# A change to a kernel

A Trainium2 kernel in raw Bass. Each change is traced through the code before it is run; then its result is given, and at the end why.

## The inputs

From the reference program:

~~~python
D_MODEL = 1024
BATCH = 1
SEQ = 512
DEPTH = 1
CONV_WIDTH = D_MODEL
CONV_SIZE = 31
SSM_WIDTH = D_MODEL // 2
SSM_GROUP = 16
SSM_GROUPS = SSM_WIDTH // SSM_GROUP
SSM_STATE = 64
DT_MIN = 0.001
DT_MAX = 0.1
RMS_EPS = 1e-6
LN_EPS = 1e-5
IN_SPLITS = (2 * CONV_WIDTH, CONV_WIDTH, SSM_WIDTH, SSM_WIDTH, D_MODEL, D_MODEL)
IN_WIDTH = sum(IN_SPLITS)
IN_OFFSETS = [int(v) for v in np.cumsum(IN_SPLITS)[:-1]]
DEPTH_2 = 2
N_EVEN = (DEPTH_2 + 1) // 2
N_ODD = DEPTH_2 // 2
NORM_EPS = 1e-6
D_FF = 2816
CONV_WIDTH_2 = D_MODEL // 2
CONV_GROUPS = 8
CONV_TAPS = 3
RWKV_WIDTH = D_MODEL - CONV_WIDTH_2
RWKV_HEAD = 64
RWKV_HEADS = RWKV_WIDTH // RWKV_HEAD
DECAY_RANK = 32
ICLR_RANK = 32
GATE_RANK = 96
RWKV_GN_EPS = 64e-5
RWKV_SHIFT_COLS = 3 * RWKV_WIDTH + DECAY_RANK + ICLR_RANK + GATE_RANK
EVEN_IN = 3 * CONV_WIDTH_2 + RWKV_SHIFT_COLS
MLA_HEADS = 8
Q_RANK = 384
KV_RANK = 256
NOPE_DIM = 128
ROPE_DIM = 64
V_DIM = 128
QK_DIM = NOPE_DIM + ROPE_DIM
ROPE_THETA = 10000.0
def setup_inputs(seed=0):
    out = dict(first_inputs(seed))
    for name, value in second_inputs(seed + 1).items():
        if name != "x":
            out[name + "_2"] = value
    return out
def setup_inputs(seed=0):
    import zlib
    import numpy as np
    out = dict(_drawn_inputs(seed))
    spreads = {}
    factors = {'conv_ln_bias': 3.199,
     'ssm_lambda_re': 8.0,
     'ssm_b_re': 2.859,
     'ssm_b_im': 2.893,
     'ssm_c_re': 2.885,
     'ssm_c_im': 2.822,
     'b_ssm_glu': 8.0,
     'rwkv_w_up_2': 4.399,
     'rwkv_a0_2': 5.451,
     'rwkv_k_k_2': 5.859,
     'rwkv_k_a_2': 8.0,
     'rwkv_ln_w_2': 8.0,
     'rwkv_ln_b_2': 8.0,
     'mla_q_a_norm_2': 8.0,
     'mla_kv_a_norm_2': 8.0,
     'mla_q_norm_2': 8.0,
     'mla_k_norm_2': 8.0}
    for name, (base, spread) in spreads.items():
        noise = np.random.default_rng([zlib.crc32(name.encode()), seed]).standard_normal(out[name].shape)
        drawn = base * np.exp(spread * noise) if base else spread * noise
        out[name] = __import__('jax').numpy.asarray(drawn.astype(out[name].dtype))
    for name, factor in factors.items():
        out[name] = (out[name] * factor).astype(out[name].dtype)
    return out
~~~

## The kernel

This version passes the check below. Parts that the changes do not touch are left out, as marked.

~~~python
import math
from contextlib import ExitStack, contextmanager
import numpy as np
import concourse.bass as bass
from concourse import mybir
F32 = mybir.dt.float32
F32R = mybir.dt.float32r
I32 = mybir.dt.int32
ALU = mybir.AluOpType
ACT = mybir.ActivationFunctionType
AX = mybir.AxisListType.X
P = 128
T = 512
# ... lines 14 to 21 left out
CHUNK = 64
NCH = T // CHUNK
TT = T // P
HT = T // 2
GU = FT // 2
GU_UNITS = FT
# ... lines 28 to 46 left out
def build(nc, IN, const_small, const_mask, OUT):
    ctx = ExitStack()
    with ctx:
        base0 = (nc.sbuf_base + 63) // 64 * 64
        end0 = nc.sbuf_usable_end
        class Map:
            def __init__(self, at):
                self.at = at
            def put(self, name, shape, dt=F32):
                t = nc.alloc_sbuf_tensor_at(name, shape, dt, offset=self.at)
                n = 4
                for s in shape[1:]:
                    n *= s
                self.at += (n + 63) // 64 * 64
                assert self.at <= end0, (name, self.at, end0)
                return t
            def place(self, r, step=256):
                self.at += (r - self.at) % step
                return self.at
        def sem(name):
            return ctx.enter_context(nc.semaphore(name))
# ... lines 68 to 82 left out
        hH_at = m.place(ring_at)
# ... lines 84 to 88 left out
        banks = ctx.enter_context(nc.psum_tensor("bank", [P, 8, T], F32))
        bank = [banks[:, i, :] for i in range(8)]
        dve_step, act_step, pool_step = sem("dve_step"), sem("act_step"), sem("pool_step")
        dve_sent, act_sent, pool_sent = Sent(), Sent(), Sent()
# ... lines 93 to 104 left out
        COL, at = {}, 0
# ... lines 106 to 388 left out
        PRODUCT = {"P1": (0, "A11", 0), "P2": (1, "A12", 1), "P6": (2, "N2", 0), "P5": (3, "S1", 2), "P7": (4, "S3", 0),
# ... lines 390 to 392 left out
        PART_OF = (0, 0, 1, 1, 1, 2, 2)
# ... lines 394 to 461 left out
        def gu_hi(act, n, part):
# ... lines 463 to 466 left out
            else:
                act.wait_ge(gu_sum, sum_done(n, 1 + part))
# ... lines 469 to 474 left out
        def gu_lo(v_, n, part):
# ... lines 476 to 479 left out
            v_.wait_ge(gu_hi_ready, part_no(n, part))
# ... lines 481 to 515 left out
        def ffn_sp(sp, e):
            for c in range(2):
                n0 = GU_UNITS * e + GU * c
                U = U_F[e] + FFN_HALF * c
# ... lines 520 to 524 left out
                sp.wait_ge(gu_done, all_done(n0 + 9))
# ... lines 526 to 529 left out
        def ffn_pool(pool, e):
# ... lines 531 to 539 left out
            for c in range(2):
                n0 = GU_UNITS * e + GU * c
                U = U_F[e] + FFN_HALF * c
# ... lines 543 to 550 left out
        def ffn_act(act, e):
            s = nc.scalar
            def copy(n, name):
                b_ = gu_bank(n, 2 if name == "p5" else 0)
                act.wait_ge(gu_done, product_no(n, COPY_AFTER[name]))
                if name == "g2":
                    act.wait_ge(act_ready, ACT0 + n)
                    s.activation(gate_t[:, HT:T], b_[:, 0:HT], ACT.Identity).then_inc(gu_copied, 1)
# ... lines 559 to 564 left out
                s.activation(gu_copy_to(n, name), b_[:, 0:HT], ACT.Identity).then_inc(gu_copied, 1)
# ... lines 566 to 588 left out
            for c in range(2):
                n0 = GU_UNITS * e + GU * c
                U = U_F[e] + FFN_HALF * c
# ... lines 592 to 686 left out
        def ffn_dve(v, e):
# ... lines 688 to 723 left out
            for c in range(2):
                n0 = GU_UNITS * e + GU * c
                U = U_F[e] + FFN_HALF * c
# ... lines 727 to 801 left out
                for j in range(DT):
                    if j:
                        x_tile(j - 1)
                    b_ = bank_of(U + 2 * j)[:, :]
                    v.wait_ge(unit_done, U + 2 * j + 2)
                    V.tensor_tensor(b_, b_, R[:, :], ALU.mult).then_inc(dve_step, 1)
                    v.wait_ge(dve_step, dve_sent(dve_step))
                    V.scalar_tensor_tensor(xT[:, j, :], b_, 0.5, xT[:, j, :], ALU.mult, ALU.add).then_inc(group_read, 1)
# ... lines 810 to 824 left out
        def gu_product(pe, n, name, first, last=True):
            block, operand, which = PRODUCT[name]
            part = PART_OF[block]
# ... lines 828 to 831 left out
            pe.wait_ge(gu_hi_ready, part_no(n, part))
# ... lines 833 to 837 left out
            def low(k):
                if sums is not None:
                    pe.wait_ge(*(turned_lo_wait if operand == "S3" else state_lo_wait)(e, k))
# ... lines 841 to 850 left out
            pe.wait_ge(gu_lo_ready, part_no(n, part))
# ... lines 852 to 921 left out
        def ffn_pe(pe, e):
            norm_at[e] = norm_no["pe"]
            for c in range(2):
                n0 = GU_UNITS * e + GU * c
                U = U_F[e] + FFN_HALF * c
# ... lines 927 to 948 left out
                last = n0 + 9
                pe.wait_ge(gu_copied, copy_no(last, "g2"))
                pe.wait_ge(gu_gate, GATE0 + counted(last + 1, 0, 1))
                pe.wait_ge(gu_up, counted(last + 1, 0, 2))
# ... lines 953 to 1117 left out
        def first_pool(pool):
# ... lines 1119 to 1121 left out
            for t_ in (Bblk[0], Bblk[1], CT[0], CT[1]):
                last = g.memset(t_[:, :, :, :], 0.0)
            last.then_inc(zeroed, 1)
            pool.wait_ge(zeroed, pool_sent(zeroed))
            def phases(i):
                p_ = i % 3
                pool.wait_ge(mats_ready, 2)
                g.tensor_tensor(ph_sin[p_][:, :], tidx[:, :], phase[:, i:i + 1].to_broadcast([P, T]), ALU.mult).then_inc(ph_ready, 1)
# ... lines 1130 to 1187 left out
        def first_act(act):
# ... lines 1189 to 1215 left out
            def tables(i):
# ... lines 1217 to 1219 left out
                turned = act_sent(act_step)
                s.activation(sinT[p_][:, :], ph_sin[p_][:, :], ACT.Sin, scale=TURN_TO_RAD / TURN).then_inc(tab_ready, 1)
                act.wait_ge(act_step, turned)
# ... lines 1223 to 1344 left out
        def first_dve(v):
# ... lines 1346 to 1449 left out
            g_, b_ = COL["glu_b"], COL["glu_b"] + 4
            v.wait_ge(setup_ps, PAR23_PS)
            V.tensor_copy(par[:, pre_.stop:g_], bank[7][:, pre_.stop - 2 * P:g_ - 2 * P]).then_inc(setup_rd, 1)
            V.tensor_scalar(par[:, g_:b_], bank[7][:, g_ - 2 * P:b_ - 2 * P], 0.5, None, M).then_inc(setup_rd, 1)
            V.tensor_copy(par[:, b_:NPAR], bank[7][:, b_ - 2 * P:NPAR - 2 * P]).then_inc(setup_rd, 1)
# ... lines 1455 to 1620 left out
        def first_pe(pe):
# ... lines 1622 to 1735 left out
            def group_sum(b_, j, src):
                r_ = slice(32 * (j % 4), 32 * (j % 4) + 32)
                return mm(bank[b_][r_, :], ones[:, 0:32], src, start=j < 4, stop=j >= DT - 4)
# ... lines 1739 to 1793 left out
        a = Map(ARENA)
        yc = a.put("yc", [P, 4, T])
        rT = a.put("rT", [P, 4, T])
        kT_at = a.at
        kT = a.put("kT", [P, 4, T])
# ... lines 1799 to 1806 stand in the diff
        Sm = a.put("Sm", [P, 2, T])
        b_w_at = a.at
# ... lines 1809 to 1815 stand in the diff
        z25 = a.put("z25", [P, T])
        pad = a.put("pad", [P, T + 8])
        masks = a.put("masks", [P, 10, CHUNK])
        lora_g = a.put("lora_g", [P, T])
        a_w = a.put("a_w", [P, 4, T])
        wend = a.put("wend", [P, 4, NCH])
        v_tok = a.put("v_tok", [P, 4, T])
        b = Map(hH_at)
        Grb = b.put("Grb", [P, 2, T])
        Grk = b.put("Grk", [P, 2, T])
        Nl = b.put("Nl", [P, 2, T])
        M1 = b.put("M1", [P, 2, T])
        Xm = b.put("Xm", [P, 2, T])
# ... lines 1829 to 1834 stand in the diff
        b = Map(prep2_at)
        q_ += [b.put(f"prep{k}", [P, T]) for k in range(16, 20)]
        mixH = Map(kT_at).put("mixH", [P, DT, T], F32R)
        mixL = Map(b_w_at).put("mixL", [P, DT, T], F32R)
        ld_mask, MASKS_LOADED = ld_ssm, 96 + 64
        rw = {nm: sem("rw_" + nm) for nm in (
            "shifted", "rk_w", "rate", "vt_ps", "vt_rd", "z_act", "lr_ps", "sig_act", "csum", "exp_act", "kk_dve", "kk_sq", "kk_ps", "kk_max",
            "kk_root", "prep", "bon_in", "bon_ps", "bon_out", "tr_ps", "tr_rd", "gr_ps", "gr_rd", "nt_rd", "hv_ps", "hv_rd",
            "dinit", "nl", "m1_ps", "m1_rd", "d_ps", "d_rd", "xz_ps", "x_rd", "z_rd", "ft_ps", "ft_rd",
            "e_rd", "pt_ps", "pt_rd", "q_ps", "q_rd", "ch_ps", "ch_rd", "yi_ps", "gn_dve",
            "gn_act", "gn_ps", "g_ps", "done", "seen")}
        E_LEVELS = 5
        def d_no(w, lv, e_):
            both = lv < E_LEVELS - 1
            return w * (4 * E_LEVELS - 2) + 4 * lv + (2 if both else 1) * e_
        def d_read(w, lv, kind, e_):
            both = lv < E_LEVELS - 1
            return w * (4 * E_LEVELS - 2) + 4 * lv + (2 if both and kind == "dt" else 0) + e_ + 1
# ... lines 1853 to 1856 left out
        GRAMS = ["nt", "nt2", "dm", "h", "rb", "rk"]
        OTHER_HALF = ("nt2", "dm")
        MASKED = ["dm", "h", "rb", "rk"]
        def gr_no(w, kind):
            return 6 * w + GRAMS.index(kind) + 1
# ... lines 1862 to 1868 stand in the diff
                return bank[6 + i]
            if w == 0 and name in ("nt", "rb"):
                return bank[4 + i]
            if name == "nt2":
                return bank[2 + i]
# ... lines 1874 to 1878 left out
        def part(c):
            return slice(64 * c, 64 * c + 64)
        def mask_b(k):
            return masks[:, k:k + 1, :].to_broadcast([P, NCH, CHUNK])
        def m4(ap2):
            return ap2.rearrange("p (m c) -> p m c", m=4)
        def b8(ap2):
            return ap2.rearrange("p (g c) -> p g c", c=CHUNK)
        def jm(ap2):
            return ap2.rearrange("p (j m c) -> p j m c", j=2, c=CHUNK)
        def chunks_of(x, w, c):
            return x[:, 2 * w:2 * w + 2, :].rearrange("p j (m c t) -> p j m c t", c=2, t=CHUNK)[:, :, :, c, :]
        def chunk_at(x, jj, c):
            return x[:, c % 2, part(4 * jj + c // 2)]
        def chunk_half(x, jj, c, e_):
            return x[part(e_), c % 2, part(4 * jj + c // 2)]
# ... lines 1895 to 1900 left out
        def even_pool(pool):
# ... lines 1902 to 1908 left out
            for c in range(15):
                split_lo(pool, U_EC - 3 + c)
                if c >= 2 and c % 3 == 2 and c < 14:
# ... lines 1912 to 1916 left out
                    g.tensor_tensor(Q(9), rT[:, J, :], kT[:, J, :], ALU.mult).then_inc(pool_step, 1)
# ... lines 1918 to 1920 left out
                elif c >= 3 and c % 3 == 0:
# ... lines 1922 to 1924 left out
                    g.tensor_tensor(rT[:, J, :], rT[:, J, :], Q(3), ALU.mult).then_inc(rw["rk_w"], 1)
# ... lines 1926 to 1928 left out
            for w in range(2):
                for lv in range(E_LEVELS):
                    for jj in range(2):
                        if lv == 0:
                            pool.wait_ge(rw["nt_rd"], 2 * w + jj + 1)
                        n_ = 2 * E_LEVELS * w + 2 * lv + jj
                        if n_ >= 2:
                            pool.wait_ge(rw["m1_ps"], n_ - 1)
                        g.tensor_tensor(b8(Nl[:, jj, :]), b8(NT[:, jj, :]), mask_b(1 + lv), ALU.mult).then_inc(rw["nl"], 1)
            for u in range(U_EO + 2, U_F[1]):
                split_lo(pool, u)
        def even_act(act):
            s = nc.scalar
            act.wait_ge(unit_done, U_EI)
            act.dma_start(masks[:, :, :], const_mask[:, 0:10 * CHUNK].rearrange("p (k c) -> p k c", c=CHUNK)).then_inc(ld_mask, 16)
# ... lines 1944 to 1962 left out
            def values_out(J):
                act.wait_ge(rw["vt_ps"], J + 1)
                s.activation(v_tok[:, J, :], bank[7][:, :], ACT.Copy).then_inc(rw["vt_rd"], 1)
# ... lines 1966 to 1990 left out
            def operand_out(w, name):
                for jj in range(2):
                    src = op_bank(name, jj, w)[:, :]
                    if name == "nt2":
                        act.wait_ge(rw["gr_ps"], gr_no(w, "nt2"))
                        s.activation(NT[:, jj, :], src, ACT.Copy).then_inc(rw["nt_rd"], 1)
                    elif name == "hv":
                        act.wait_ge(rw["hv_ps"], 2 * w + jj + 1)
                        s.activation(hv[:, jj, :], src, ACT.Copy).then_inc(rw["hv_rd"], 1)
                    elif name in ("b", "k", "a"):
                        i = TURNS[w].index(name)
                        act.wait_ge(rw["tr_ps"], 6 * w + 2 * i + jj + 1)
                        s.activation({"b": b_tok, "k": k_tok, "a": a_tok}[name][:, jj, :], src, ACT.Copy).then_inc(rw["tr_rd"], 1)
            def mix_hi(j, src):
                s.activation(mixH[:, j, :], src, ACT.Identity).then_inc(h_hi2, 1)
            def group_squares(w):
                for jj in range(2):
                    act.wait_ge(rw["gn_dve"], 4 * w + jj + 1)
                    s.activation(tmp[1 + jj][:, :], rT[:, 2 * w + jj, :], ACT.Square).then_inc(rw["gn_act"], 1)
# ... lines 2010 to 2017 left out
            def group_gates(w):
                for jj in range(2):
                    act.wait_ge(rw["g_ps"], 2 * w + jj + 1)
                    s.activation(tmp[1 + jj][:, :], gate_bank(w, jj)[:, :], ACT.Copy).then_inc(rw["gn_act"], 1)
            def group_affine(w, jj):
                j = 2 * w + jj
                act.wait_ge(rw["gn_dve"], 4 * w + 2 + jj + 1)
                s.activation(rT[:, j, :], rT[:, j, :], ACT.Identity, scale=pc("ln_w", j), bias=pc("ln_b", j)).then_inc(rw["gn_act"], 1)
            for name in ("nt2", "b", "a"):
                operand_out(0, name)
            for w in range(2):
                for lv in range(E_LEVELS):
                    for jj in range(2):
                        n_ = 2 * E_LEVELS * w + 2 * lv + jj
                        act.wait_ge(rw["m1_ps"], n_ + 1)
                        s.activation(M1[:, jj, :], bank[jj][:, :], ACT.Copy).then_inc(rw["m1_rd"], 1)
                    if w == 0:
                        for name in LEVEL_FILL[lv]:
                            operand_out(0, name)
                        continue
                    if lv == 0:
                        group_squares(0)
                        act.wait_ge(rw["gr_ps"], gr_no(1, "rk"))
                        act.wait_ge(rw["tr_ps"], 12)
                    elif lv == 1:
                        group_logs(0)
                    elif lv == 2:
                        group_roots(0)
                    elif lv == 4:
                        group_gates(0)
                        for jj in range(2):
                            group_affine(0, jj)
# ... lines 2050 to 2057 stand in the diff
                            operand_out(1, name)
            for j in range(2):
                act.wait_ge(rw["done"], j + 1)
                mix_hi(4 + j, rT[:, j, :])
            split_hi(act, U_EO + 2)
# ... lines 2063 to 2071 left out
            mix_hi(6, rT[:, 2, :])
            split_hi(act, U_EO + 5)
            act.wait_ge(rw["done"], 4)
            mix_hi(7, rT[:, 3, :])
# ... lines 2076 to 2088 left out
        def even_dve(v):
# ... lines 2090 to 2095 left out
            V.memset(tmp[5][:, :].rearrange("p (c t) -> p c t", t=CHUNK)[:, :, 0:1], 0.0).then_inc(dve_step, 1)
# ... lines 2097 to 2105 left out
            def shift_in(n_):
                dst = ((rT, kT, vT)[n_ // 4][:, n_ % 4, :] if n_ < 12 else (z24, z25)[n_ - 12][:, :])
# ... lines 2108 to 2120 left out
            for J in range(5):
# ... lines 2122 to 2163 left out
                if J < 4:
                    v.wait_ge(rw["exp_act"], 3 * J + 3)
                    V.tensor_copy(wend[:, J, :], Q(3).rearrange("p (c t) -> p c t", t=CHUNK)[:, :, CHUNK - 1]).then_inc(dve_step, 1)
# ... lines 2167 to 2170 left out
                    V.scalar_tensor_tensor(a_w[:, J, :], Q(6), -1.0, Q(5), M, M).then_inc(dve_step, 1)
# ... lines 2172 to 2182 left out
            def last_conv(n_):
# ... lines 2184 to 2188 left out
                    V.scalar_tensor_tensor(tmp[2][:, :], pad[:, 1:1 + T], pc("ecw", 7), tmp[2][:, :], M, A).then_inc(dve_step, 1)
                elif n_ == 3:
                    V.scalar_tensor_tensor(tmp[2][:, :], pad[:, 2:2 + T], pc("ecw", 11), tmp[2][:, :], M, A).then_inc(dve_step, 1)
                else:
                    V.tensor_tensor(yc[:, 3, :], tmp[2][:, :], tmp[3][:, :], M).then_inc(dve_step, 1)
# ... lines 2194 to 2199 stand in the diff
                V.tensor_tensor(b8(dst[:, jj, :]), b8(op_bank(name, jj, w)[:, :]), mask_b(k), M).then_inc(rw["gr_rd"], 1)
                v.wait_ge(rw["gr_rd"], dve_sent(rw["gr_rd"]))
            def inverse_start(w):
                for jj in range(2):
                    dt_ = b8(DTm[:, jj, :])
                    v.wait_ge(rw["gr_ps"], gr_no(w, "nt"))
                    V.tensor_tensor(dt_, b8(op_bank("nt", jj, w)[:, :]), mask_b(0), M).then_inc(dve_step, 1)
                    v.wait_ge(dve_step, dve_sent(dve_step))
                    V.tensor_tensor(dt_, dt_, eye_b, A).then_inc(rw["dinit"], 1)
                    dve_sent(rw["dinit"])
            def operand_out(w, name):
                if name == "nt":
                    inverse_start(w)
                for jj in range(2):
                    if name in MASKED:
                        masked_out(w, name, jj)
                    if name == "dm":
                        d_ = b8(Dm[:, jj, :])
                        V.tensor_tensor(d_, d_, eye_b, A).then_inc(rw["dinit"], 1)
                        v.wait_ge(rw["dinit"], dve_sent(rw["dinit"]))
            def group_center(w):
                for jj in range(2):
                    y_ = rT[:, 2 * w + jj, :]
# ... lines 2223 to 2225 left out
            def group_scale(w, jj):
                y_ = rT[:, 2 * w + jj, :]
# ... lines 2228 to 2230 left out
            def group_finish(w, jj):
                y_ = rT[:, 2 * w + jj, :]
# ... lines 2233 to 2240 left out
            for name in ("nt", "dm", "h", "rb"):
                operand_out(0, name)
            for w in range(2):
# ... lines 2244 to 2246 left out
                for lv in range(E_LEVELS):
                    if lv < E_LEVELS - 1:
                        for jj in range(2):
                            v.wait_ge(rw["d_ps"], d_no(w, lv, jj) + 1)
                            V.tensor_tensor(Dm[:, jj, :], bank[4 + jj][:, :], Dm[:, jj, :], A).then_inc(rw["d_rd"], 1)
                            dve_sent(rw["d_rd"])
                    for jj in range(2):
# ... lines 2254 to 2260 stand in the diff
                    if w and lv < 4:
                        lo_out(lv, yc[:, lv, :])
                    if w and lv == 3:
# ... lines 2264 to 2288 stand in the diff
                        V.scalar_tensor_tensor(Sm[:, jj, part(c + 1)], bank[4 + jj][:, part(c)], wend[:, J(jj), c:c + 1],
                                               chunk_at(Qm, jj, c), M, A).then_inc(rw["ch_rd"], 1)
                        dve_sent(rw["ch_rd"])
                    if w == 0:
                        for name in OPERAND_FILL[c - 1]:
                            operand_out(1, name)
                    elif c == 1:
                        for j in range(2):
                            lo_out(4 + j, rT[:, j, :])
                for c in range(2):
                    v.wait_ge(rw["yi_ps"], 2 * w + c + 1)
                    V.tensor_copy(chunks_of(rT, w, c), jm(bank[6 + c][:, :])).then_inc(rw["e_rd"], 1)
# ... lines 2301 to 2304 left out
            for jj in range(2):
                group_finish(1, jj)
                lo_out(6 + jj, rT[:, 2 + jj, :])
# ... lines 2308 to 2325 left out
        def even_pe(pe):
# ... lines 2327 to 2368 left out
            LEFT = {"nt": b_w, "nt2": b_w, "dm": a_w, "h": kT, "rb": b_w, "rk": kT}
            RIGHT = {"nt": a_w, "nt2": a_w, "dm": b_w, "h": a_w, "rb": rT, "rk": rT}
            def operand(w, name):
                for jj in range(2):
# ... lines 2373 to 2382 left out
                    elif name == "k":
                        pe.wait_ge(rw["gr_rd"], masked_no(w, "dm", jj))
# ... lines 2385 to 2390 left out
                    elif name == "hv":
                        if w == 0:
                            pe.wait_ge(rw["tr_rd"], 4 + jj + 1)
                        pe.wait_ge(rw["gr_rd"], masked_no(w, "h", jj))
                    elif name == "rb" and w == 0:
                        pe.wait_ge(rw["dinit"], dt_init(0, jj))
                    elif name == "rk" and w == 0:
                        pe.wait_ge(rw["hv_rd"], jj + 1)
                    elif name == "rb":
                        pe.wait_ge(rw["hv_rd"], 2 * w + jj + 1)
                    elif name == "rk":
                        pe.wait_ge(rw["gr_rd"], masked_no(w, "rb", jj))
                    if name in ("b", "k", "a"):
                        arr = {"b": b_w, "k": kT, "a": a_w}[name]
# ... lines 2405 to 2407 left out
                    elif name == "hv":
                        blocks(out, lambda c, g_: st(Hm, c, jj, g_), lambda c, g_: tk(v_tok, c, jj, g_, 2 * w), rw["hv_ps"])
                if name in GRAMS:
                    for J in range(2 * w, 2 * w + 2):
                        for m_ in range(TT):
                            for e_, c in ((0, 0), (1, 1), (0, 1), (1, 0)):
                                t_ = part(2 * m_ + c)
                                half = part(1 - c if name in OTHER_HALF else c)
                                ins = mm(op_bank(name, e_, w)[half, part(4 * (J % 2) + m_)], LEFT[name][part(e_), J, t_], RIGHT[name][part(e_), J, t_],
                                         start=True, stop=True)
                    ins.then_inc(rw["gr_ps"], 1)
            def st(x, c, e_, g_):
                return x[part(c), e_, part(g_)]
            def tk(x, c, e_, g_, first=0):
                return x[part(c), first + g_ // 4, part(2 * (g_ % 4) + e_)]
            def blocks(out, lhs, rhs, done):
                for g_ in range(NCH):
                    for c in range(2):
                        ins = mm(out[part(c), part(g_)], lhs(c, g_), rhs(c, g_), start=True, stop=True)
                ins.then_inc(done, 1)
            def inverse_sides(e_):
                for g_ in range(NCH):
                    for c in range(2):
                        ins = mm(bank[e_][part(c), part(g_)], st(Nl, 1 - c, e_, g_), st(Dm, 1 - c, e_, g_), start=True, stop=True)
                ins.then_inc(rw["m1_ps"], 1)
            def inverse_grow(e_, both):
                for g_ in range(NCH):
                    if both:
                        for c in range(2):
                            ins_d = mm(bank[4 + e_][part(1 - c), part(g_)], st(DTm, c, e_, g_), st(M1, c, e_, g_), start=True, stop=True)
                    for c in range(2):
                        ins = mm(bank[6 + e_][part(c), part(g_)], st(M1, c, e_, g_), st(DTm, c, e_, g_), start=True, stop=True)
# ... lines 2440 to 2442 left out
            def turned(first, pairs, done, stop=True):
                for g_ in range(NCH):
                    for n_, (lhs, rhs) in enumerate(pairs):
                        for c, e_ in ((0, 0), (1, 1), (0, 1), (1, 0)):
                            ins = mm(bank[first + c][part(e_), part(g_)], lhs(c, e_, g_), rhs(c, e_, g_),
                                     start=n_ == 0 and (stop or g_ == 0), stop=stop and n_ == len(pairs) - 1)
                ins.then_inc(done, 1)
            def group_means(w):
                for jj in range(2):
                    pe.wait_ge(rw["e_rd"], 2 * w + 2)
                    mm(gn_bank(w, jj)[:, :], bones[:, :], rT[:, 2 * w + jj, :], start=True, stop=True).then_inc(rw["gn_ps"], 1)
# ... lines 2454 to 2458 left out
                for jj in range(2):
                    if w == 0:
                        pe.wait_ge(rw["gn_act"], 2 + jj + 1)
                    c_ = slice(P * (2 * w + jj), P * (2 * w + jj) + P)
                    mm(gate_bank(w, jj)[:, :], lora_g[:, c_], z25[:, :], start=True, stop=True).then_inc(rw["g_ps"], 1)
# ... lines 2464 to 2469 stand in the diff
                    if first:
                        pe.wait_ge(rw["dinit"], d_init(w, e_))
                        pe.wait_ge(rw["tr_rd"], 6 * w + (4 if w else 2) + e_ + 1)
                    else:
                        pe.wait_ge(rw["d_rd"], w * (4 * E_LEVELS - 2) + 4 * (lv - 1) + e_ + 1)
                        if looped:
                            pe.sem_inc(rw["seen"])
                    inverse_sides(e_)
                if between:
                    between()
                for e_ in range(2):
                    pe.wait_ge(rw["m1_rd"], 2 * E_LEVELS * w + 2 * lv + e_ + 1)
                    if first:
                        pe.wait_ge(rw["dinit"], dt_init(w, e_))
                        if w:
                            pe.wait_ge(rw["e_rd"], e_ + 1)
                        else:
                            pe.wait_ge(rw["gr_rd"], masked_no(0, "rb", e_))
                    else:
                        pe.wait_ge(rw["d_rd"], w * (4 * E_LEVELS - 2) + 4 * (lv - 1) + 2 + e_ + 1)
                        if looped:
                            pe.sem_inc(rw["seen"])
# ... lines 2492 to 2500 stand in the diff
                with pe.Fori(1, FULL) as lv:
                    level(1, lv, looped=True)
                level(1, FULL, last=True, between=lambda: group_gate(0))
            for w in range(2):
                J = lambda jj: 2 * w + jj
                if w == 0:
                    levels_first_half()
# ... lines 2508 to 2523 stand in the diff
                vt = lambda c, e_, g_: tk(v_tok, c, e_, g_, 2 * w)
# ... lines 2525 to 2535 stand in the diff
                def from_state(c, jj):
                    for e_ in range(2):
                        ins = mm(bank[6 + c % 2][part(e_), part(4 * jj + c // 2)], state(c, jj, e_), a_w[part(e_), J(jj), part(c)],
                                 start=False, stop=c >= 6 and jj == 1)
                    return ins
                for c in range(1, 7):
                    for jj in range(2):
                        if c == 1:
                            pe.wait_ge(rw["pt_rd"], 2 * w + 2)
                            pe.wait_ge(rw["q_rd"], 2 * w + 1)
                        else:
                            pe.wait_ge(rw["ch_rd"], 12 * w + 2 * (c - 2) + jj + 1)
                        for e_ in range(2):
# ... lines 2549 to 2556 stand in the diff
                        ins.then_inc(rw["yi_ps"], 1)
                    if w == 0:
                        for name in OPERAND_FILL[c - 1]:
                            operand(1, name)
                for jj in range(2):
# ... lines 2562 to 2579 left out
        a = Map(ARENA)
        vv = a.put("v_rows", [P, TT, D])
        odd_at = a.at
# ... lines 2583 to 2585 left out
        kp_at = a.at
        kp = a.put("k_rope", [P, AH_, T])
        q2 = a.put("q_rope_other_half", [P, 4, 2, P])
        oH = Map(odd_at).put("o_hi", [P, AH_, T], F32R)
        oL = Map(odd_at + (AH_ + 4) * 4 * T).put("o_lo", [P, AH_, T], F32R)
# ... lines 2591 to 2602 left out
        prob_at = a.at
        prob = [a.put(f"prob{i}", [P, TRI[TT]]) for i in range(2)]
        probT = [a.put(f"probT{i}", [P, TRI[TT]]) for i in range(2)]
        b = Map(prob_at)
        cc = b.put("c_all", [P, 6, T])
        wv = b.put("w_v", [P, 2, D])
        assert b.at <= a.at, (b.at, a.at)
        prob_end = a.at
        b = Map(odd_at + 4 * 4 * 4 * T)
        pos_i = b.put("pos_i", [P, T], I32)
        b = Map(odd_at + 24 * 4 * T)
        rt = [b.put(f"rope_t{i}", [P, T]) for i in range(4)]
        b = Map(hH_at)
        cqH = b.put("cq_hi", [P, 3, T], F32R)
        cqL = b.put("cq_lo", [P, 3, T], F32R)
        b = Map(kp_at)
        cvH = b.put("cv_hi", [P, 2, T], F32R)
        cvL = b.put("cv_lo", [P, 2, T], F32R)
        assert b.at <= odd_at + 24 * 4 * T
        b = Map(prob_end)
# ... lines 2623 to 2625 left out
        mla = {nm: sem("mla_" + nm) for nm in (
            "sel", "angle", "table", "c_sq", "c_ps", "c_root", "c_norm", "c_hi", "c_lo", "pe_gain",
            "side_ps", "side_rd", "sq", "ss_mm", "qs_rd", "qs_ps", "q_root", "k_root", "q_scale", "rk",
# ... lines 2629 to 2651 left out
        def odd_act(act):
            s = nc.scalar
            act.wait_ge(unit_done, U_OI)
            act.dma_start(pos_i[:, :], IN["positions_2"][0:1, :].to_broadcast([P, T])).then_inc(lsem, 16)
# ... lines 2656 to 2663 left out
            def c_root(g_, dst, dim):
                act.wait_ge(mla["c_ps"], g_ + 1)
                s.activation(dst[:, :], bank[5 - g_][:, :], ACT.Sqrt, scale=1.0 / dim, bias=EPS6).then_inc(mla["c_root"], 1)
# ... lines 2667 to 2688 left out
            for m_ in range(20):
# ... lines 2690 to 2701 left out
                elif m_ == 15:
                    act.wait_ge(mla["rope_t"], 4)
                    odd_tiles = qp[:, :, :].rearrange("p h (i two c) -> p h i two c", two=2, c=P)[:, :, :, 1, :]
# ... lines 2705 to 2721 left out
            for h in range(AH_):
                for part, (b_, lo_, hi_) in enumerate(((4, PTO[0], PTO[1]), (6, PTO[2], TRI[TT]))):
                    if part and h + 1 < AH_:
                        exps(h + 1, TILE_ORDER[:2])
                    act.wait_ge(mla["t_ps"], 3 * h + (1, 3)[part])
                    if h >= 2:
                        act.wait_ge(mla["o_ps"], h - 1)
                    s.activation(probT[h % 2][:, lo_:hi_], bank[b_][:, 0:hi_ - lo_], ACT.Copy).then_inc(mla["t_act"], 1)
# ... lines 2730 to 2748 left out
        def odd_dve(v):
# ... lines 2750 to 2761 left out
            V.tensor_copy(selp_f[:, 0:100:33], bones[:, 0:1].to_broadcast([P, 4])).then_inc(dve_step, 1)
            dve_sent(dve_step)
            V.tensor_copy(selp_f[:, 128:228:33], bones[:, 64:65].to_broadcast([P, 4])).then_inc(dve_step, 1)
            v.wait_ge(dve_step, dve_sent(dve_step))
            V.tensor_copy(sel_pe[:, 0:4], bones[:, 64:65].to_broadcast([P, 4])).then_inc(mla["sel"], 1)
# ... lines 2767 to 2771 left out
            def c_norm(g_, rr, js, gname):
                v.wait_ge(mla["c_root"], g_ + 1)
# ... lines 2774 to 2843 left out
            def k_scale(h):
                b_ = side_bank("key", h)
                v.wait_ge(mla["side_ps"], side_no("key", h))
                V.tensor_tensor(kp[:, h, :], b_[:, :], kdup[:, :], M).then_inc(dve_step, 1)
                dve_sent(dve_step)
                V.tensor_tensor(kn[:, h, :], b_[:, :], kn[:, h, :], M).then_inc(mla["side_rd"], 1)
                dve_sent(mla["side_rd"])
            for m_ in range(20):
# ... lines 2852 to 2865 left out
                if m_ == 9:
                    v.wait_ge(mla["k_root"], 1)
                    V.reciprocal(rk8[0:64, :], rk8[0:64, :]).then_inc(mla["rk"], 1)
# ... lines 2869 to 2939 left out
        def odd_pe(pe):
# ... lines 2941 to 2947 left out
            def side(what, i):
# ... lines 2949 to 2962 left out
                else:
                    pe.wait_ge(mla["rk"], 1)
# ... lines 2965 to 2968 left out
            def head_sum(m_):
# ... lines 2970 to 2974 left out
                else:
                    b_, h = (bank[5], m_) if m_ < 8 else (bank[4], m_ - 12)
# ... lines 2977 to 3060 left out
            for h in range(AH_):
# ... lines 3062 to 3072 left out
                for s_ in range(TT):
                    for i in range(s_, TT):
                        o_ = PTO[s_] + (i - s_) * P
                        b_ = (4, 5, 6, 6)[s_]
# ... lines 3077 to 3179 left out
def constants():
# ... lines 3181 to 3183 left out
    blocks = (i[:, None] // 64 == i[None, :] // 64).astype(np.float32)
# ... lines 3185 to 3191 left out
    masks = []
# ... lines 3193 to 3198 left out
    masks = [np.concatenate([x[0:64, 0:64], x[64:128, 64:128]]).astype(np.float32) for x in masks]
    masks.append(np.where(t <= s, 0.0, NEG).astype(np.float32))
    masks.append(np.eye(P, dtype=np.float32)[(i // 32 ^ 1) * 32 + i % 32])
# ... lines 3202 to 3233 left out
~~~

## The check

Each version is built for the chip and then run in the instruction-level simulator with its race detector on. The run must end, and the outputs must be finite and agree with the reference within bounds. A version can fail by a data race, a semaphore race, a deadlock, NaN or inf, wrong values, a read of memory that it has not written, or a refusal by the build. The simulator fills memory that was never written with NaN and refuses most reads of bytes that still belong to an earlier tile.

## Change 1, to the kernel above

~~~diff
--- before.py
+++ after.py
@@ -1799,8 +1799,10 @@
         prep_at = a.at
         NT = a.put("NT", [P, 2, T])
         DTm = a.put("DTm", [P, 2, T])
+        b_tok_at = a.at
         b_tok = a.put("b_tok", [P, 2, T])
         k_tok = a.put("k_tok", [P, 2, T])
+        hv_at = a.at
         hv = a.put("hv", [P, 2, T])
         PT = a.put("PT", [P, 2, T])
         Qm = a.put("Qm", [P, 2, T])
@@ -1809,7 +1811,9 @@
         b_w = a.put("b_w", [P, 4, T])
         prep2_at = a.at
         Dm = a.put("Dm", [P, 2, T])
+        a_tok_at = a.at
         a_tok = a.put("a_tok", [P, 2, T])
+        a_tok_end = a.at
         vT = a.put("vT", [P, 4, T])
         z24 = a.put("z24", [P, T])
         lora = a.put("lora", [P, T])
@@ -1829,6 +1833,18 @@
         Zm = b.put("Zm", [P, 2, T])
         Hm = b.put("Hm", [P, 2, T])
         assert b.at <= ARENA
+        BLOCK = 4 * CHUNK
+        block_cols = Map(hH_at).put("block_cols", [P, (a_tok_end - hH_at) // BLOCK, CHUNK])
+        def two_blocks(rows, at0, n0, at1, n1):
+            for at_ in (at0, at1):
+                assert (at_ - hH_at) % BLOCK == 0
+            i0, i1 = (at0 - hH_at) // BLOCK + n0, (at1 - hH_at) // BLOCK + n1
+            assert i0 < i1
+            return block_cols[rows, i0:i1 + 1:i1 - i0, :]
+        def two_results(rows, b_, g_):
+            return bank[b_ + 2 * (g_ // 4)][rows, :].rearrange("p (two m c) -> p two m c", two=2, c=CHUNK)[:, :, g_ % 4, :]
+        def results(b_, i):
+            return banks[:, b_:b_ + 3:2, 4 * CHUNK * i:4 * CHUNK * (i + 1)]
         b = Map(prep_at)
         q_ = [b.put(f"prep{k}", [P, T]) for k in range(16)]
         assert b.at == b_w_at
@@ -1862,7 +1878,7 @@
         def masked_no(w, kind, i):
             return 8 * w + 2 * MASKED.index(kind) + i + 1
         OPERAND_FILL = [["nt", "nt2"], ["dm", "b"], ["k", "a"], ["h"], ["hv", "rb"], ["rk"]]
-        LEVEL_FILL = [["k", "hv"], [], [], [], ["rk"]]
+        LEVEL_FILL = [["k", "hv"], [], [], [], []]
         TURNS = [("b", "a", "k"), ("b", "k", "a")]
         def op_bank(name, i, w=0):
             if w == 0 and name in ("nt2", "h"):
@@ -2050,8 +2066,8 @@
                     if lv < 4:
                         mix_hi(lv, yc[:, lv, :])
                 for jj in range(2):
-                    act.wait_ge(rw["xz_ps"], 4 * w + 2 + jj + 1)
-                    s.activation(Zm[:, jj, :], bank[2 + jj][:, :], ACT.Copy).then_inc(rw["z_rd"], 1)
+                    act.wait_ge(rw["xz_ps"], 2 * w + jj + 1)
+                    s.activation(Zm[:, jj, :].rearrange("p (j c) -> p j c", j=2), results(jj, 0), ACT.Copy).then_inc(rw["z_rd"], 1)
                 if w == 0:
                     for names in OPERAND_FILL:
                         for name in names:
@@ -2194,6 +2210,7 @@
                 v.wait_ge(dve_step, dve_sent(dve_step))
             v.wait_ge(ld_mask, MASKS_LOADED)
             eye_b = mask_b(9)
+            eye_jm = masks[:, 9:10, :].unsqueeze(1).to_broadcast([P, 2, 4, CHUNK])
             def masked_out(w, name, jj):
                 dst, k = {"dm": (Dm, 6), "h": (Hm, 7), "rb": (Grb, 8), "rk": (Grk, 8)}[name]
                 v.wait_ge(rw["gr_ps"], gr_no(w, name))
@@ -2254,7 +2271,7 @@
                         v.wait_ge(rw["d_ps"], d_no(w, lv, jj) + (2 if lv < E_LEVELS - 1 else 1))
                         V.tensor_tensor(DTm[:, jj, :], bank[6 + jj][:, :], DTm[:, jj, :], A).then_inc(rw["d_rd"], 1)
                         v.wait_ge(rw["d_rd"], dve_sent(rw["d_rd"]))
-                    if w == 0 and lv == E_LEVELS - 1:
+                    if w == 0 and lv == 0:
                         operand_out(0, "rk")
                     if w == 0:
                         last_conv(lv)
@@ -2264,25 +2281,24 @@
                         for jj in range(2):
                             group_scale(0, jj)
                 for jj in range(2):
-                    v.wait_ge(rw["xz_ps"], 4 * w + jj + 1)
-                    V.tensor_copy(Xm[:, jj, :], bank[jj][:, :]).then_inc(rw["x_rd"], 1)
+                    v.wait_ge(rw["xz_ps"], 2 * w + jj + 1)
+                    V.tensor_copy(Xm[:, jj, :].rearrange("p (j c) -> p j c", j=2), results(jj, 1)).then_inc(rw["x_rd"], 1)
                     dve_sent(rw["x_rd"])
                 if w:
                     for jj in range(2):
                         group_finish(0, jj)
                 v.wait_ge(rw["pt_ps"], w + 1)
                 for c in range(2):
-                    V.tensor_tensor(b8(PT[:, c, :]), b8(bank[4 + c][:, :]), eye_b, A).then_inc(rw["pt_rd"], 1)
+                    V.tensor_tensor(jm(PT[:, c, :]), results(4 + c, 1).rearrange("p j (m c) -> p j m c", c=CHUNK), eye_jm, A).then_inc(rw["pt_rd"], 1)
                     dve_sent(rw["pt_rd"])
+                for c in range(2):
+                    V.tensor_tensor(chunks_of(a_w, w, c), results(4 + c, 0).rearrange("p j (m c) -> p j m c", c=CHUNK), chunks_of(rT, w, c), A).then_inc(rw["ft_rd"], 1)
+                    v.wait_ge(rw["ft_rd"], dve_sent(rw["ft_rd"]))
                 v.wait_ge(rw["q_ps"], w + 1)
                 for c in range(2):
                     wend_b = wend[:, 2 * w:2 * w + 2, c::2].unsqueeze(3).to_broadcast([P, 2, 4, CHUNK])
                     V.tensor_tensor(jm(Qm[:, c, :]), jm(bank[c][:, :]), wend_b, M).then_inc(rw["q_rd"], 1)
                     v.wait_ge(rw["q_rd"], dve_sent(rw["q_rd"]))
-                v.wait_ge(rw["ft_ps"], 2 * w + 1)
-                for c in range(2):
-                    V.tensor_tensor(chunks_of(a_w, w, c), jm(bank[2 + c][:, :]), chunks_of(rT, w, c), A).then_inc(rw["ft_rd"], 1)
-                    v.wait_ge(rw["ft_rd"], dve_sent(rw["ft_rd"]))
                 for c in range(1, 7):
                     for jj in range(2):
                         v.wait_ge(rw["ch_ps"], 12 * w + 2 * (c - 1) + jj + 1)
@@ -2464,6 +2480,20 @@
             for name in ("nt", "nt2", "dm", "b", "a", "h", "rb"):
                 operand(0, name)
             FULL = E_LEVELS - 1
+            def blocks_of_two(e_):
+                for g_ in range(NCH):
+                    for c in range(2):
+                        ins = mm(two_results(part(c), e_, g_), st(DTm, c, e_, g_),
+                                 two_blocks(part(c), hv_at, NCH * e_ + g_, a_tok_at, NCH * (g_ // 4) + 2 * (g_ % 4) + e_),
+                                 start=True, stop=True)
+                ins.then_inc(rw["xz_ps"], 1)
+            def turned_two():
+                for g_ in range(NCH):
+                    for c, e_ in ((0, 0), (1, 1), (0, 1), (1, 0)):
+                        ins = mm(two_results(part(e_), 4 + c, g_), st(Xm, c, e_, g_),
+                                 two_blocks(part(c), hH_at, NCH * e_ + g_, b_tok_at, NCH * (g_ // 4) + 2 * (g_ % 4) + e_),
+                                 start=True, stop=True)
+                ins.then_inc(rw["pt_ps"], 1)
             def level(w, lv, first=False, last=False, between=None, looped=False):
                 for e_ in range(2):
                     pe.wait_ge(rw["nl"], 2 * E_LEVELS * w + 2 * lv + e_ + 1)
@@ -2492,9 +2522,10 @@
                     inverse_grow(e_, not last)
             def levels_first_half():
                 level(0, 0, first=True, between=lambda: [operand(0, name) for name in LEVEL_FILL[0]])
+                operand(0, "rk")
                 with pe.Fori(1, FULL) as lv:
                     level(0, lv, looped=True)
-                level(0, FULL, last=True, between=lambda: operand(0, "rk"))
+                level(0, FULL, last=True)
             def levels_second_half():
                 level(1, 0, first=True, between=lambda: group_means(0))
                 group_sums(0)
@@ -2508,16 +2539,13 @@
                 else:
                     levels_second_half()
                 for e_ in range(2):
-                    pe.wait_ge(rw["d_rd"], d_read(w, E_LEVELS - 1, "dt", e_))
-                    blocks(bank[e_], lambda c, g_: st(DTm, c, e_, g_), lambda c, g_: tk(a_tok, c, e_, g_), rw["xz_ps"])
-                for e_ in range(2):
+                    pe.wait_ge(rw["d_rd"], d_read(w, E_LEVELS - 1, "dt", 1))
                     pe.wait_ge(rw["hv_rd"], 2 * w + e_ + 1)
                     if w:
                         pe.wait_ge(rw["gn_act"], 6 + e_ + 1)
                     else:
                         pe.wait_ge(rw["gr_rd"], masked_no(0, "rk", e_))
-                    blocks(bank[2 + e_], lambda c, g_: st(DTm, c, e_, g_), lambda c, g_: st(hv, c, e_, g_), rw["xz_ps"])
-                stX = lambda c, e_, g_: st(Xm, c, e_, g_)
+                    blocks_of_two(e_)
                 stZ = lambda c, e_, g_: st(Zm, c, e_, g_)
                 bt = lambda c, e_, g_: tk(b_tok, c, e_, g_)
                 kt = lambda c, e_, g_: tk(k_tok, c, e_, g_)
@@ -2525,11 +2553,12 @@
                 rb = lambda c, e_, g_: st(Grb, c, e_, g_)
                 rk = lambda c, e_, g_: st(Grk, c, e_, g_)
                 pe.wait_ge(rw["x_rd"], 2 * w + 2)
-                turned(4, [(stX, bt)], rw["pt_ps"])
+                pe.wait_ge(rw["gr_rd"], masked_no(w, "rb", 1))
+                turned_two()
                 pe.wait_ge(rw["z_rd"], 2 * w + 2)
                 turned(0, [(bt, stZ), (kt, vt)], rw["q_ps"])
                 pe.wait_ge(rw["gr_rd"], masked_no(w, "rk", 1))
-                turned(2, [(stX, rb)], rw["ft_ps"])
+                pe.wait_ge(rw["ft_rd"], 2 * w + 2)
                 turned(6, [(stZ, rb), (vt, rk)], rw["ft_ps"], stop=False)
                 def state(c, jj, e_):
                     return chunk_half(Qm, jj, 0, e_) if c == 1 else Sm[part(e_), jj, part(c)]
@@ -2549,8 +2578,7 @@
                             ins = mm(bank[4 + jj][part(e_), part(c)], chunk_half(PT, jj, c, e_), state(c, jj, e_), start=True, stop=True)
                         ins.then_inc(rw["ch_ps"], 1)
                     if c == 1:
-                        pe.wait_ge(rw["ft_rd"], 2 * w + 2)
-                        pe.wait_ge(rw["ft_ps"], 2 * w + 2)
+                        pe.wait_ge(rw["ft_ps"], w + 1)
                     for jj in range(2):
                         ins = from_state(c, jj)
                     if c == 6:
~~~

### Trace

1. Hunks, in order.
- Layout: `b_tok_at`, `hv_at`, `a_tok_at` and `a_tok_end` are recorded, and no tile moves.
- `block_cols` is an F32 alias from `hH_at` to `a_tok_end`. New helpers are `two_blocks`, `two_results` and `results`.
- `LEVEL_FILL` loses `rk` at level 4.
- ACT: Zm is read from `results(jj, 0)`, at `xz_ps` 2w+jj+1.
- DVE: `eye_jm` is new. `rk` is masked out at lv 0. Xm comes from `results(jj, 1)`, PT from `results(4 + c, 1)`, and the a_w update from `results(4 + c, 0)`, now before the Q step.
- PE: `blocks_of_two` and `turned_two` are new. `operand(0, "rk")` moves ahead of the Fori. Waits on d_rd, gr_rd (rb) and ft_rd change, and `ft_ps` now counts one per w.

2. Does the alias address the right bytes? BLOCK is 256 bytes, one chunk of 64 fp32. `hv_at` is prep_at+16384. `a_tok_at` is prep_at + 8·4096 + 8192 + 4096 = prep_at+45056. For e=0, g=0 the pair is hv block 0 and a_tok block 0, 28672 bytes or 7168 elements apart. For e=1, g=5 it is hv block 13, equal to `hv[:, 1, part(5)]`, and a_tok block 8+2+1=11, equal to `tk`'s row 1, chunk 3. For e=1, g=7 it is 15 and 8+6+1=15. The slice `i0:i1 + 1:i1 - i0` yields exactly two entries, and the last stays below a_tok_end.

3. Is the other pair legal? Grb is first in `Map(hH_at)`, so block 8e+g is `st(Grb, c, e, g)`. The b_tok index is `tk`'s. Its step is (ARENA−hH_at + 32768)/4 elements plus a small shift. It reaches the 16-bit failure at 32768 elements only when ARENA−hH_at is near 98304 bytes. The tiles after ARENA sum to about 111 KB of roughly 208 KiB, and xT needs 16 KB more, so the gap is smaller than that. Alignment is asserted in `two_blocks`; ARENA's definition is left out.

4. Matmul shapes. The moving operand is [64, 2, 64], 128 columns, and the output is [64, 2, 64] in one bank at columns 64m and 256+64m. For e=0, g=0..3 go to bank 0 and g=4..7 to bank 2; for e=1, to banks 1 and 3. `results(1, 0)` takes banks 1 and 3, columns 0..255: the hv product, right for Zm. Index 1 is the a_tok product, right for Xm. Chunk g=4j+m lands in column 64g. One instruction reading two PSUM banks is permitted by the Trainium skill's Advanced Engine Details.

5. `turned_two`: c=1, g=6 goes to bank 4+1+2=7, m=2, half 0 Grb and half 1 b_tok. `results(5, 0)` is `5:8:2`, banks 5 and 7. The F part goes to `chunks_of(a_w, w, c)` in shape [P,2,4,64]. The PT part adds `eye_jm`, whose `unsqueeze(1)` gives [P,1,1,64] broadcast to [P,2,4,64]. Each has one PSUM input. The values match the former expressions.

6. Can the accumulation bits go wrong? Every paired matmul has start=True and nothing accumulates on it. The later `turned(6, ..., stop=False)` starts at g=0 for each bank and each 64-row half, clearing those quadrants, so stale bits in 6 and 7 vanish. The F values there have been read first: `pe.wait_ge(rw["ft_rd"], 2 * w + 2)`.

7. Counts. `xz_ps` rises 2 per w; waits are 1,2 then 3,4. `ft_ps` rises 1 per w; PE waits w+1, and the DVE wait is removed because `pt_ps` covers both results. `ft_rd` reaches 2w+2 before turned(6). DVE reaches it after pt_ps only, so there is no cycle with q_ps.

8. `rk` moved. PE waits hv_rd 1 and 2; ACT produces those after its level-0 M1 copies and k, hv, both issued in level 0's `between`. DVE takes `rk` after its lv-0 DTm reads, which level 0's inverse_grow feeds. The loop's first trip then waits for d_rd counts already posted. No deadlock. The `rk` bank in w=0 is in left-out lines; the wait before `blocks_of_two`, `masked_no(0, "rk", e_)`, fits banks 2 and 3.

9. PE overwrites. `blocks_of_two(0)` writes banks 0 and 2, after level 4's m1_rd and the rk read, or gn_act 7 in w=1. `turned_two` writes 4..7, after `d_read(..., "dt", 1)` and x_rd; w=0's yi reads of 6 and 7 were waited for by e_rd in level (1,0). `turned(0, ...)` overwrites 0 and 1 only after x_rd and z_rd. Grb is covered by `masked_no(w, "rb", 1)`.

10. Do ACT and DVE share a bank? Formerly ACT copied `bank[2 + jj]` and DVE `bank[jj]`, disjoint banks. Now for w=0, jj=0 ACT waits `xz_ps` >= 1 and reads banks 0 and 2, columns 0..255. DVE waits the same `xz_ps` >= 1 and reads banks 0 and 2, columns 256..511. Both cover all 128 partitions. After the increment nothing orders them: ACT waits on no x_rd and DVE on no z_rd. At jj=1 the same happens on banks 1 and 3. The Trainium skill's PSUM page says ScalarE and VectorE reading one bank × quadrant together raise PSUM_COLLISION, disjoint columns included, and colliding reads mostly return wrong data.

11. Could something else separate the two reads? ACT comes from its level-4 M1 copies. DVE comes from the level-4 DTm read that PE itself waits for, and then `last_conv(4)` at w=0. In w=1 ACT may be in group_gates and group_affine. These shift times, but no semaphore edge fixes an order. Each reader's first access can start on the shared increment.

12. The steps on a_w: PE's gram and turn reads of a_w[2w:2w+2] precede pt_ps in order, and the w=1 grams use rows 2 and 3. That place closes on `v.wait_ge(rw["pt_ps"], w + 1)`.

13. Weighing: indices, counts, overwrites and accumulation bits hold. The fault met first is the unordered ACT and DVE read pair on banks 0 and 2 at w=0, a PSUM bank conflict. The doubt is whether the detector counts two reads in one bank as a conflict; if it does not, the values come out right. The forecast is a bank conflict.

Verdict before the run: it fails with a data race (chance of passing: 42 in 100).

### Result

The version read memory that it had not written, or went out of bounds.

~~~text
RuntimeError: Attempt to read data for sbuf tensor block_cols_174 (id: 131) accessed memory that's potentially conflicting with
  - hv_150 (line 56, 
~~~

## Trying a fix

The message, cut after its first entry, refuses a read through block_cols_174 of bytes that belong to hv_150. In order: `operand_out` on ACT writes `hv[:, jj, :]`, then `blocks_of_two` reads those bytes through `two_blocks`, which indexes a separate tensor placed over them with `Map(hH_at).put("block_cols", ...)`. Nothing is ever written under that name. That `put`, with its reads, set the fault off. The a_tok half of the pair, and Grb and b_tok in `turned_two`, have the same slip. This repair gives writer and reader one tensor without moving bytes: all four names become views of the covering tensor. Apart from that, step 10's ACT and DVE reads of one bank pair get an order from a wait on x_rd.

~~~diff
--- before.py
+++ after.py
@@ -1835,5 +1835,11 @@
         assert b.at <= ARENA
         BLOCK = 4 * CHUNK
-        block_cols = Map(hH_at).put("block_cols", [P, (a_tok_end - hH_at) // BLOCK, CHUNK])
+        block_mem = Map(hH_at).put("block_cols", [P, (a_tok_end - hH_at) // BLOCK * CHUNK])
+        block_cols = block_mem[:, :].rearrange("p (n c) -> p n c", c=CHUNK)
+        def block_rows(at_):
+            assert (at_ - hH_at) % BLOCK == 0
+            i = (at_ - hH_at) // 4
+            return block_mem[:, i:i + 2 * T].rearrange("p (j t) -> p j t", j=2)
+        Grb, b_tok, hv, a_tok = [block_rows(at_) for at_ in (hH_at, b_tok_at, hv_at, a_tok_at)]
         def two_blocks(rows, at0, n0, at1, n1):
             for at_ in (at0, at1):
@@ -2068,4 +2074,5 @@
                 for jj in range(2):
                     act.wait_ge(rw["xz_ps"], 2 * w + jj + 1)
+                    act.wait_ge(rw["x_rd"], 2 * w + jj + 1)
                     s.activation(Zm[:, jj, :].rearrange("p (j c) -> p j c", j=2), results(jj, 0), ACT.Copy).then_inc(rw["z_rd"], 1)
                 if w == 0:
~~~

Writes and reads of the four tiles now name one tensor at unchanged addresses. mixH already overlays NT and DTm, and its first pieces, which lie over kT, are written while NT and DTm are in use, which suggests ownership goes by bytes, so a wide owner should not disturb its neighbours. The added wait makes no cycle, since the Xm copies need only xz_ps. Risks are a check that covers the whole span between two blocks, slicing with a step on a rearranged view, and a hidden later fault. Chance of passing: 68 in 100.

The patched version failed with a data race.

~~~text
PsumBankConflict: PSUM bank conflict (core 0): PE WRITE(bank) and the earlier DVE READ(bank) both use PSUM bank 1, partitions 64-95, and nothing orders them: the earlier instruction is DVE instruction #1019 and engine PE is only synchronized with DVE instructions through #1018. Two engines may not access one 2048-byte PSUM bank within the same 32-partition quadrant at the same time, reads included and whether or not their bytes overlap (here partitions 0-127 on DVE and 64-127 on PE): the bank is one single-ported RAM per partition and the hardware does not arbitrate. On trn2 the NEFF runs to completion and NRT reports TRAINIUM_NC_ERROR_TYPE_PSUM_COLLISION (NRT_EXEC_COMPLETED_WITH_ERR, code 1004), a colliding read can return corrupted data and a colliding Activation or DVE write is mostly dropped; measured for every pairing of a PE write, an Activation read or write and a DVE read or write in one block, clean across quadrants and across banks. Order the two with a semaphore wait, or put them on different banks. (neuron-cc's scheduler fences such pairs, in a pass concourse does not run
~~~

### A second try, on top of the first

The first try's fault is gone: the aliased reads now pass, and one that it hid shows. The message (its end cut) has PE writing bank 1, partitions 64-127, after DVE read #1019, with PE synchronized only through #1018. The Q loop reads `bank[c]`, most likely #1018 and #1019. At c == 1 PE waits q_rd for 2w+1, the first. Before the change its later wait for ft_rd 2w+2 covered the second, because DVE raised ft_rd after the Q loop. The change moved the a_w update ahead of that loop, so the cover was lost. `operand(1, "nt")` then writes, likely to bank 1; its second matmul, e_ = 1 with c = 1, takes exactly rows 64-127. PE has to wait for both Q reads; the existing q_rd wait is the place.

~~~diff
--- before.py
+++ after.py
@@ -2579,5 +2579,5 @@
                         if c == 1:
                             pe.wait_ge(rw["pt_rd"], 2 * w + 2)
-                            pe.wait_ge(rw["q_rd"], 2 * w + 1)
+                            pe.wait_ge(rw["q_rd"], 2 * w + 2)
                         else:
                             pe.wait_ge(rw["ch_rd"], 12 * w + 2 * (c - 2) + jj + 1)
~~~

q_rd rises twice per w, so 2w+2 is reached exactly when both Q reads are done, and every later PE write to bank 0 or 1 follows them. No cycle arises: the DVE Q loop needs only q_ps and earlier waits, and PE has posted q_ps. What remains is an order that the old ft_ps or ft_rd waits supplied elsewhere, above all in the second half, and the left-out waits that share these banks. Chance of passing: 82 in 100.

The patched version passed the check.

The pass confirms that one owning tensor satisfies the ownership check and that waiting for both Q reads clears the reported bank conflict; it was not run on a chip. For the check the patches cure the faults. That the fill writes bank 1 was inferred from left-out lines. The x_rd wait was not tested alone. The q_rd wait also puts the first chain products after the second Q read, although in the printed lines they read only what the first one produced.

## Why change 1 failed

Two rules decide the case. The first is the check's: bytes are read under the tensor that owns them. Before the change each of the four tiles was read under the name that wrote it. `hv_rd` and `tr_rd` already ordered the producers of hv and a_tok, and the addresses were right. A chip sees only addresses, so that refusal marks no wrong data there.

The second comes from the PSUM page: two engines must not access one bank × quadrant at the same time, reads included. A wait for a count covers only the work that precedes that increment. The order of DVE's Q and a_w steps was therefore what protected bank 1, and nothing in the change replaced it. By that page this fault is a hazard on a chip, and so is the unordered read pair of step 10. The run of change 1 itself stopped on neither of them but on the ownership refusal, and the next paragraph speaks of that refusal alone.

On a chip. Only the checker objects to this; by the code and the pages no harm to the result on a chip follows (not run).

The trace in hindsight. Step 2 asked "Does the alias address the right bytes?" and closed on arithmetic. Its numbers recount correctly (7168 elements, blocks 13 and 11), but it assumed that equal bytes suffice. Neither it nor step 3 asked who writes under the name `block_cols`.

Step 10's conflict is a separate fault, reached after the refused matmul, so step 13 was wrong to call it the fault met first. The patched version orders the two readers with ACT's wait on `x_rd`. No run stopped on that pair, so none shows the message it would have given; the later bank conflict does state that the detector counts reads.

Step 7 checked that `ft_rd` reaches 2w+2 before turned(6), but not what else the old wait on it had covered. Step 9 looked at the writes of `turned(0, ...)` and stopped before the c = 1 fills. The second run most likely failed there, though the bank of the fill stands in left-out lines. Step 13 was therefore also wrong to say that the overwrites hold.

To carry over. When a change reads existing tiles through a new tensor laid over their addresses, look for a write under that tensor's own name before checking offsets; this simulator refuses most such reads even where the bytes are right. When a read moves past a semaphore increment, recheck each wait that relied on their old order.
